# A change to a kernel

A Trainium2 kernel in raw Bass. Each change is traced through the code before it is run; then its result is given, and at the end why.

## The inputs

From the reference program:

~~~python
D_MODEL = 1024
BATCH = 1
SEQ = 128
DEPTH = 1
DEC_BATCH = 1
DEC_SEQ = 512
PAST_LEN = 128
GRID_W = 64
HEAD_DIM = 64
A_HEADS = 8
A_KV_HEADS = 2
A_WINDOW = 128
A_BLOCK = 128
B_HEADS = 8
NA_ROWS = 8
NA_COLS = 16
D_FF = -(-8 * D_MODEL // (3 * 256)) * 256
ROPE_BASE = 10000.0
RMS_EPS = 1e-6
NEG = -1e30
A_Q = A_HEADS * HEAD_DIM
A_KV = A_KV_HEADS * HEAD_DIM
B_W = B_HEADS * HEAD_DIM
D_IN = A_Q + 2 * A_KV + 3 * B_W + 2 * D_MODEL
SPLITS = [A_Q, A_Q + A_KV, A_Q + 2 * A_KV, A_Q + 2 * A_KV + B_W,
          A_Q + 2 * A_KV + 2 * B_W, A_Q + 2 * A_KV + 3 * B_W,
          A_Q + 2 * A_KV + 3 * B_W + D_MODEL]
kernel_name = "hybrid_dit_window_natten_prefix_step"
_drawn_inputs = setup_inputs
def setup_inputs(seed: int = 0) -> dict:
    key = jax.random.key(seed)
    ks = jax.random.split(key, 26)
    f32 = jnp.float32
    nrm = lambda k, s: jax.random.normal(k, s, dtype=f32)
    return {
        "x_prompt": nrm(ks[0], (BATCH, SEQ, D_MODEL)),
        "x_sample": nrm(ks[1], (DEC_BATCH, DEC_SEQ, D_MODEL)),
        "cache_a_k": nrm(ks[2], (DEC_BATCH, DEPTH, PAST_LEN, A_KV_HEADS, HEAD_DIM)),
        "cache_a_v": nrm(ks[3], (DEC_BATCH, DEPTH, PAST_LEN, A_KV_HEADS, HEAD_DIM)),
        "cache_b_k": nrm(ks[4], (DEC_BATCH, DEPTH, PAST_LEN, B_HEADS, HEAD_DIM)),
        "cache_b_v": nrm(ks[5], (DEC_BATCH, DEPTH, PAST_LEN, B_HEADS, HEAD_DIM)),
        "c": nrm(ks[6], (DEC_BATCH, D_MODEL)),
        "c_ctx": nrm(ks[7], (D_MODEL,)),
        "w_ada": nrm(ks[8], (DEPTH, D_MODEL, 6 * D_MODEL)) * (0.5 * D_MODEL ** -0.5),
        "b_ada": nrm(ks[9], (DEPTH, 6 * D_MODEL)) * 0.02,
        "g_attn": 1.0 + 0.05 * nrm(ks[10], (DEPTH, D_MODEL)),
        "w_in": nrm(ks[11], (DEPTH, D_MODEL, D_IN)) * D_MODEL ** -0.5,
        "q_norm_a": 1.0 + 0.05 * nrm(ks[12], (DEPTH, HEAD_DIM)),
        "k_norm_a": 1.0 + 0.05 * nrm(ks[13], (DEPTH, HEAD_DIM)),
        "q_norm_b": 1.0 + 0.05 * nrm(ks[14], (DEPTH, HEAD_DIM)),
        "k_norm_b": 1.0 + 0.05 * nrm(ks[15], (DEPTH, HEAD_DIM)),
        "sink_a": nrm(ks[16], (DEPTH, A_HEADS)),
        "rpb_b": 0.1 * nrm(ks[17], (DEPTH, B_HEADS, 2 * NA_ROWS - 1, 2 * NA_COLS - 1)),
        "w_out_a": nrm(ks[18], (DEPTH, A_Q, D_MODEL)) * A_Q ** -0.5,
        "w_out_b": nrm(ks[19], (DEPTH, B_W, D_MODEL)) * B_W ** -0.5,
        "w_o": nrm(ks[20], (DEPTH, D_MODEL, D_MODEL)) * D_MODEL ** -0.5,
        "g_ffn": 1.0 + 0.05 * nrm(ks[21], (DEPTH, D_MODEL)),
        "w_gate": nrm(ks[22], (DEPTH, D_MODEL, D_FF)) * D_MODEL ** -0.5,
        "w_up": nrm(ks[23], (DEPTH, D_MODEL, D_FF)) * D_MODEL ** -0.5,
        "w_down": nrm(ks[24], (DEPTH, D_FF, D_MODEL)) * D_FF ** -0.5,
    }
def setup_inputs(seed=0):
    import zlib
    import numpy as np
    out = dict(_drawn_inputs(seed))
    spreads = {}
    factors = {'cache_a_k': 7.559,
     'cache_a_v': 6.153,
     'cache_b_k': 5.789,
     'cache_b_v': 4.335,
     'q_norm_a': 8.0,
     'q_norm_b': 8.0,
     'sink_a': 64.0,
     'rpb_b': 8.0,
     'g_ffn': 3.932}
    for name, (base, spread) in spreads.items():
        noise = np.random.default_rng([zlib.crc32(name.encode()), seed]).standard_normal(out[name].shape)
        drawn = base * np.exp(spread * noise) if base else spread * noise
        out[name] = __import__('jax').numpy.asarray(drawn.astype(out[name].dtype))
    for name, factor in factors.items():
        out[name] = (out[name] * factor).astype(out[name].dtype)
    return out
~~~

## The kernel

This version passes the check below. Parts that the changes do not touch are left out, as marked.

~~~python
import numpy as np
import concourse.bass as bass
from concourse import mybir
from contextlib import ExitStack, contextmanager
P = 128
D_MODEL, D_FF = 1024, 2816
CTX, LAT = 128, 512
T = CTX + LAT
TH = T // 2
KT = D_MODEL // P
GRID_W, HD = 64, 64
ROWS = LAT // GRID_W
# ... lines 13 to 15 left out
BIG = 3.0e38
# ... lines 17 to 20 left out
RING = 4
N_QKV = 18
U_GATE = N_QKV
N_GATE = 8
N_GATE_ATT = 7
U_OUT = U_GATE + N_GATE
U_MERGE = U_OUT + 4
U_WO = U_MERGE + 12
U_FFN = U_WO + KT
FF_PARTS = [8, 8, 6]
N_UNITS = U_FFN + sum(2 * f + KT for f in FF_PARTS)
SHIFT1, SCALE1, GATE1, SHIFT2, SCALE2, GATE2 = range(6)
# ... lines 33 to 36 left out
V_BADA, V_GATTN, V_GFFN, V_GAIN, V_SINK, N_VEC = 0, 48, 56, 64, 68, 76
C_IDENT, C_HEADS, C_ONE, C_COS, C_SIN, C_MASK, N_CONST = 0, 128, 130, 131, 643, 1155, 1667
QA, KA, QB, KB, VA_T, VB_T = 0, 4, 5, 9, 13, 14
N_STAT = 13
STAT_COLS = 10
class Chain:
    def __init__(self, eng, sem):
        self.eng, self.sem, self.n, self.loop = eng, sem, 0, 0
    def mark(self, ins):
        ins.then_inc(self.sem, 1)
        self.n += 1
    def wait(self):
        self.eng.wait_ge(self.sem, self.n + self.loop)
# ... lines 50 to 58 left out
def hybrid_dit_program(nc, x_t, c_t, c_row, w_scale1, w_ada, w_main, vecs, consts, cache_ka,
# ... lines 60 to 62 left out
    ds = bass.ds
    ctx = ExitStack()
    with ctx:
        def sb(name, shape, dt=F32, scope=ctx):
            return scope.enter_context(nc.sbuf_tensor(name, shape, dt))
        def sem(name):
            return ctx.enter_context(nc.semaphore(name))
        vec = sb("vec", [P, N_VEC])
        cst = sb("cst", [P, C_COS])
        mod = sb("mod", [P, 48 * 2])
# ... lines 73 to 78 stand in the diff
        csilu = sb("csilu", [P, 4 * KT * 2])
        stat_sd = sb("stat_sd", [P, N_STAT * STAT_COLS])
        stat_r = sb("stat_r", [P, N_STAT * STAT_COLS])
        x = sb("x", [P, KT * T])
        stage = sb("stage", [P, RING, 1024])
        w_hi = sb("w_hi", [P, RING, 1024], F32R)
        w_lo = sb("w_lo", [P, RING, 1024], F32R)
        h_hi = sb("h_hi", [P, KT, T], F32R)
        h_lo = sb("h_lo", [P, KT, T], F32R)
# ... lines 88 to 102 stand in the diff
        ta, tb = scr_tile(0), scr_tile(1)
        ft = [scr_tile(4), scr_tile(5)]
        fp = [scr_tile(6), scr_tile(7)]
        with ExitStack() as s1:
            qk = sb("qk", [P, N_STAT, T], scope=s1)
# ... lines 108 to 121 left out
            cbc, junk = bb_flat[:, 0:2048], bb_flat[:, 2048:3072]
            ada1_st = ([qk[:, :, :].rearrange("p a t -> p (a t)")[:, i * 1024:(i + 1) * 1024] for i in range(8)]
                       + [vf[:, :, :].rearrange("p a t -> p (a t)")[:, i * 1024:(i + 1) * 1024] for i in range(2)])
        with ExitStack() as s2:
            y_hi = sb("y_hi", [P, KT, T], F32R, scope=s2)
            y_lo = sb("y_lo", [P, KT, T], F32R, scope=s2)
            m_hi = sb("m_hi", [P, KT, T], F32R, scope=s2)
            m_lo = sb("m_lo", [P, KT, T], F32R, scope=s2)
        ps = ctx.enter_context(nc.psum_tensor("ps", [P, 8, 512], F32))
        ident, heads1, one1 = cst[:, C_IDENT:C_IDENT + P], cst[:, C_HEADS:C_HEADS + 2], cst[:, C_ONE:C_ONE + 1]
        BC = [KA] + list(range(QB, QB + 4)) + list(range(KB, KB + 4))
        def slot_ps(s):
            return ps[:, 2 * s:2 * s + 2, 0:TH]
# ... lines 135 to 141 stand in the diff
        bias_in = [sem(f"bias_in{i}") for i in range(4)]
        ada1_in = [sem(f"ada1_in{i}") for i in range(ADA1_SLOTS)]
        ada2_in = [sem(f"ada2_in{i}") for i in range(ADA2_SLOTS)]
        cbc_in = sem("cbc_in")
# ... lines 146 to 148 left out
        eps_set = sem("eps_set")
        c_tanh = sem("c_tanh")
        c_ready = sem("c_ready")
        ada_pe = sem("ada_pe")
        ada_dve = sem("ada_dve")
        mod1 = sem("mod1")
# ... lines 155 to 160 stand in the diff
        hi_done, lo_done, pe_unit = sem("hi_done"), sem("lo_done"), sem("pe_unit")
        act_read = sem("act_read")
        dve_read = sem("dve_read")
        qsq_done, ss_done, stat_sqrt, stat_ready = (sem(n) for n in ("qsq_done", "ss_done", "stat_sqrt", "stat_ready"))
# ... lines 165 to 171 left out
        cb_tanh, cbc_ready, m32_done, mhi_done, m_ready = (sem(n) for n in ("cb_tanh", "cbc_ready", "m32_done", "mhi_done", "m_ready"))
# ... lines 173 to 232 left out
        def load_x(eng, k):
            eng.dma_start(x[:, k * T:(k + 1) * T], x_t[:, k, :]).then_inc(x_in[k], 16)
        block = ctx.enter_context(nc.Block())
        @block.sync
        def _(sp):
            def load_unit(u, slot):
                sp.dma_start(stage[:, slot, :], w_main[u, :, :]).then_inc(stage_in[slot], 16)
            def load_pair(k):
                for m, src in enumerate((w_scale1[k, :, :], w_ada[k, :, :])):
                    slot = (2 * k + m) % ADA1_SLOTS
# ... lines 243 to 289 left out
            with sp.Fori(0, n4) as i:
                for j in range(RING):
                    u = U_WO + j
                    sp.wait_ge(lo_done, i * RING + (u - RING + 1))
                    sp.dma_start(stage[:, u % RING, :], w_main[ds(i * RING + u, 1), :, :].rearrange("a p n -> p (a n)")
                                 ).then_inc(stage_in[u % RING], 16)
            for u in range(U_WO + n4 * RING, N_UNITS):
                load_next(u)
            for n in range(KT):
                sp.wait_ge(y_done, n + 1)
                sp.dma_start(y_t[:, n, :], x[:, n * T:(n + 1) * T]).then_inc(out_y, 16)
            sp.wait_ge(out_kv, 64)
            sp.wait_ge(out_y, 16 * KT)
# ... lines 303 to 309 stand in the diff
                    pool.wait_ge(bc_done, i - 3)
                r = stat_r[:, tile * STAT_COLS:(tile + 1) * STAT_COLS].unsqueeze(2).to_broadcast([P, STAT_COLS, HD])
                nc.gpsimd.tensor_copy(r_wide[i % 4].rearrange("p (c d) -> p c d", d=HD), r).then_inc(wide_done, 1)
        @block.scalar
        def _(act):
            own = Chain(act, act_own)
            def split_hi(u, slot):
# ... lines 317 to 365 stand in the diff
                act.dma_start(dst, src).then_inc(cache_in, 16)
            split_hi(3, 3)
            for u in range(N_QKV):
                slot = u % 3 if u < VB_T else u % 2
# ... lines 370 to 378 stand in the diff
                    fn, kw, dst = ACT.Copy, {}, vf[:, u - VA_T, :]
                if u <= KA or u == VA_T:
                    act.activation(halves(dst), src[:, :, 0:TH], fn, **kw).then_inc(act_read, 1)
                else:
                    act.activation(dst[:, 0:CTX], src[:, 0, 0:CTX], fn, **kw)
                    r0 = (TH - CTX) // GRID_W
                    act.activation(grid_cols(dst)[:, 0:r0, :],
                                   src[:, 0, CTX:TH].rearrange("p (r c) -> p r c", c=GRID_W), fn, **kw)
                    act.activation(grid_cols(dst)[:, r0:ROWS, :],
                                   src[:, 1, 0:TH].rearrange("p (r c) -> p r c", c=GRID_W), fn, **kw).then_inc(act_read, 1)
                split_hi(u + RING, u % RING)
                if u == VA_T:
                    act.wait_ge(ss_done, N_STAT)
                    act.activation(stat_sd[:, :], ps[:, 7, 0:N_STAT * STAT_COLS], ACT.Sqrt, bias=eps,
                                   scale=1.0 / HD).then_inc(stat_sqrt, 1)
# ... lines 394 to 411 left out
            def exps(r):
# ... lines 413 to 417 left out
                ins = act.activation(e_sb[r % 2][:, lo:hi], s_neg[r % 2][:, lo:hi], ACT.Exp,
                                     bias=nmax[:, r % 4:r % 4 + 1], scale=-1.0, accum_out=rsum[:, r % 4:r % 4 + 1])
                if mixer == "A":
                    head = V_SINK + t + 4 * hh
                    ins = act.activation(esink[:, r % 4:r % 4 + 1], vec[:, head:head + 1], ACT.Exp,
                                         bias=nmax[:, r % 4:r % 4 + 1])
# ... lines 424 to 427 left out
            def copy_pt(r):
# ... lines 429 to 432 left out
                whole = sum(n == P for _, n, _ in parts) * P
# ... lines 434 to 457 left out
            for n in range(KT):
                if n < 4:
                    u, merged = U_OUT + n, gates[2 * n]
                else:
                    u, merged = U_MERGE + 3 * (n - 4), ta
                    for m, dst in ((0, ta), (1, tb)):
                        act.wait_ge(pe_unit, u + 1)
                        if n > 4:
                            act.wait_ge(m_ready, n)
                        act.activation(halves(dst), slot_ps(m), ACT.Tanh, scale=0.5).then_inc(act_read, 1)
                        split_hi(u + RING, u % RING)
                        u += 1
                act.wait_ge(pe_unit, u + 1)
# ... lines 471 to 485 stand in the diff
                    for j in range(2):
                        s = 2 * j
                        act.wait_ge(pe_unit, i * 4 + (u0 + 2 * j + 1))
                        act.activation(halves(ft[j]), slot_ps(s), ACT.Tanh, scale=0.5).then_inc(tanh_done, 1)
                        split_hi(i * 4 + (u0 + 2 * j + RING), (u0 + 2 * j) % RING)
                        act.wait_ge(pe_unit, i * 4 + (u0 + 2 * j + 2))
                        split_hi(i * 4 + (u0 + 2 * j + 1 + RING), (u0 + 2 * j + 1) % RING)
                        act.wait_ge(a32_done, i * 2 + (f0 + j + 1))
                        act.activation(y_hi[:, ds(i * 2 + j, 1), :].rearrange("p a t -> p (a t)"), fp[j],
                                       ACT.Copy).then_inc(ahi_done, 1)
# ... lines 496 to 498 left out
                with act.Fori(0, turns) as i:
                    for j in range(4):
                        act.wait_ge(pe_unit, i * 4 + (u0 + j + 1))
                        split_hi(i * 4 + (u0 + j + RING), (u0 + j) % RING)
                u0 += KT
        @block.vector
        def _(dve):
            own = Chain(dve, dve_own)
            def split_lo(u, slot):
# ... lines 508 to 525 stand in the diff
            own.wait()
            dve.tensor_scalar(csilu[:, 2 * KT:4 * KT], csilu[:, 2 * KT:4 * KT], 0.5, None, ALU.mult).then_inc(c_ready, 1)
            dve.wait_ge(cb_tanh, 1)
# ... lines 529 to 547 stand in the diff
                    dve.wait_ge(ada_dve, n)
                ins = dve.tensor_tensor_reduce(out=unit if v else junk, in0=unit, in1=cbc[:, v * 1024:(v + 1) * 1024],
                                               scale=1.0, scalar=vec[:, V_BADA + tile:V_BADA + tile + 1],
                                               op0=ALU.mult, op1=ALU.add, accum_out=mod[:, 2 * tile + v:2 * tile + v + 1])
                if v:
                    ins.then_inc(ada_dve, 1)
            def ada2_part(a, v):
# ... lines 555 to 577 stand in the diff
                own.mark(dve.stream_shuffle(rope_s, lat, [(i + 16) % 32 for i in range(32)]))
                own.wait()
                own.mark(dve.tensor_tensor(rope_m, rope_s, sin[:, :], ALU.mult))
                own.mark(dve.tensor_tensor(lat, lat, cos[:, :], ALU.mult))
                own.wait()
                dve.tensor_tensor(lat, lat, rope_m, ALU.add).then_inc(rope_done, 1)
            def use_broadcast(i, tile, m):
                dve.wait_ge(bc_done, 3 * (i // 3) + 3)
                dst = qk[:, tile, :]
                dve.tensor_tensor(dst[:, 0:CTX], dst[:, 0:CTX], ps[:, 7, m * P:(m + 1) * P], ALU.mult)
                if tile == KA:
                    ins = dve.tensor_tensor(dst[:, CTX:T], dst[:, CTX:T], ps[:, 4 + m, :], ALU.mult)
                else:
                    ins = dve.tensor_tensor(grid_cols(dst), grid_cols(dst),
# ... lines 592 to 620 left out
            def negate_scores(r):
# ... lines 622 to 624 left out
                if mixer == "A":
                    col = (QA + t) * STAT_COLS + 2 * blk + hh
                    head = t + 4 * hh
                    add, scale, init = amask[:, lo:hi], stat_r[:, col:col + 1], nsink[:, head:head + 1]
                else:
                    if blk and not hh:
                        dve.wait_ge(bias_in[blk - 1], 16 * (t + 1))
                    add, scale, init = bb[:, max(blk - 1, 0), hh, lo:hi], -1.0, BIG
# ... lines 633 to 651 left out
            def take_output(r):
# ... lines 653 to 660 left out
                else:
                    w = P // ROWS
                    dst = y[:, CTX:T].rearrange("p (r c) -> p r c", r=ROWS)[:, :, (blk - 1) * w:blk * w]
# ... lines 664 to 670 left out
            for r in range(N_RB):
# ... lines 672 to 677 left out
                if ada2_sum(r):
                    ada2_part(*ada2_sum(r))
                    if ada2_sum(r) == (N_ADA2 - 1, 1):
                        dve.wait_ge(ada_dve, KT + N_ADA2)
                        dve.memset(bb[:, :, :, 0:128], 0.0).then_inc(bb_zero, 1)
                        for v in range(2):
                            at = 2 * KT * SCALE2 + v
                            ins = dve.scalar_tensor_tensor(out=gain[:, 16 + v:32:2], in0=mod[:, at:at + 2 * KT - 1:2],
# ... lines 686 to 696 left out
            for n in range(KT):
                if n < 4:
                    u, ga, gb, s = U_OUT + n, gates[2 * n], gates[2 * n + 1], (0, 2)[n % 2]
                    read = U_GATE + N_GATE
                else:
                    u, ga, gb, s = U_MERGE + 3 * (n - 4), ta, tb, 2
                    read = U_GATE + N_GATE + 2 * (n - 3)
# ... lines 704 to 706 left out
                dve.wait_ge(act_read, read)
                dve.wait_ge(pe_unit, u + 1)
                for dst, slot in ((ga, s), (gb, s + 1)):
                    ins = dve.scalar_tensor_tensor(out=halves(dst), in0=halves(dst), scalar=1.0, in1=slot_ps(slot),
                                                   op0=ALU.add, op1=ALU.mult)
                ins.then_inc(dve_read, 1)
                dve.wait_ge(dve_read, n + 1)
                dve.tensor_tensor(ga, ga, gb, ALU.add).then_inc(m32_done, 1)
                split_lo(u + RING, u % RING)
# ... lines 716 to 723 stand in the diff
                    dst = x[:, ds(n * T + t0, b - a)]
                    ins = dve.scalar_tensor_tensor(out=dst, in0=ps[:, 2 * slot + half, a:b], scalar=mod[:, ds(g + kind, 1)],
# ... lines 726 to 741 stand in the diff
                    for j in range(2):
                        s = 2 * j
                        dve.wait_ge(tanh_done, i * 2 + (f0 + j + 1))
                        own.mark(dve.scalar_tensor_tensor(out=halves(ft[j]), in0=halves(ft[j]), scalar=1.0, in1=slot_ps(s),
                                                          op0=ALU.add, op1=ALU.mult))
                        split_lo(i * 4 + (u0 + 2 * j + RING), (u0 + 2 * j) % RING)
                        dve.wait_ge(pe_unit, i * 4 + (u0 + 2 * j + 2))
                        own.wait()
                        dve.scalar_tensor_tensor(out=halves(fp[j]), in0=slot_ps(s + 1), scalar=0.5, in1=halves(ft[j]),
                                                 op0=ALU.mult, op1=ALU.mult).then_inc(a32_done, 1)
# ... lines 752 to 769 left out
        def _(pe):
            def k_products(out, w_slot, wk, r_hi, r_lo, rk, start, stop):
                w = slice(wk * P, (wk + 1) * P)
                for n, (wt, rt) in enumerate(((w_hi, r_hi), (w_hi, r_lo), (w_lo, r_hi))):
                    for half in range(2):
                        ins = pe.matmul(out[:, half, :], wt[:, w_slot, w], rt[:, rk, half * TH:(half + 1) * TH],
                                        start=start and n == 0, stop=stop and n == 2)
                return ins
            def unit(slot, w_slot, r_hi, r_lo, nk=KT, before=None):
                for k in range(nk):
                    if before:
# ... lines 781 to 797 stand in the diff
                    before(k)
                    for s, w in zip(slots, w_slots):
                        ins = k_products(slot_ps(s), w, k, r_hi, r_lo, k, k == 0, k == nk - 1)
                        if k == nk - 1:
                            ins.then_inc(pe_unit, 1)
            def scale1(k):
                slot = 2 * k % ADA1_SLOTS
                pe.wait_ge(ada1_in[slot], 16 * (1 + 2 * k // ADA1_SLOTS))
                if k >= 2:
                    pe.wait_ge(mod1, k - 1)
                for j in range(KT):
# ... lines 809 to 816 stand in the diff
            pe.wait_ge(lo_done, 3)
            for k in range(KT):
                if k + 1 < KT:
                    scale1(k + 1)
                pe.wait_ge(h_ready, k + 1)
                for u in range(3):
                    ins = k_products(slot_ps(u), u, k, h_hi, h_lo, k, k == 0, k == KT - 1)
                    if k == KT - 1:
                        ins.then_inc(pe_unit, 1)
            def tile_stats(i):
# ... lines 827 to 833 stand in the diff
                if rnd:
                    pe.wait_ge(bc_used, 3 * rnd)
                else:
                    pe.wait_ge(act_read, VA_T - 1)
                for m in range(3):
                    i = 3 * rnd + m
                    pe.wait_ge(wide_done, i + 1)
                    for c in range(5):
# ... lines 842 to 855 stand in the diff
                    broadcasts(u - VB_T)
            for i in range(5):
                pe.wait_ge(act_read, VA_T + i + 1)
# ... lines 859 to 863 left out
                src = vf[:, i, :]
# ... lines 865 to 926 left out
            for n in range(KT):
# ... lines 928 to 933 left out
                else:
                    u, s = U_MERGE + 3 * (n - 4), 2
                    for m in range(2):
                        pe.wait_ge(lo_done, u + 1)
                        if n == 4:
                            pe.wait_ge(dve_read, 3)
                        else:
                            pe.wait_ge(act_read, U_GATE + N_GATE + 2 * (n - 5) + m + 1)
                        unit(m, u % RING, h_hi, h_lo).then_inc(pe_unit, 1)
                        u += 1
                    pe.wait_ge(dve_read, n)
                pe.wait_ge(lo_done, u + 1)
                for k in range(KT):
                    if n == 0:
                        pe.wait_ge(y_ready, k + 1)
                    ins = k_products(slot_ps(s + k // 4), u % RING, k, y_hi, y_lo, k, k % 4 == 0, k % 4 == 3)
# ... lines 950 to 975 stand in the diff
                    for j in range(2):
                        f = i * 2 + (2 * skip + j)
                        for m in range(2):
                            pe.wait_ge(lo_done, i * 4 + (u0 + 4 * skip + 2 * j + m + 1))
                            if m == 0:
                                if part == 0:
                                    pe.wait_ge(a32_done, f - 1)
                                else:
                                    pe.wait_ge(dve_read, read - 2 + 2 * j)
                                    pe.wait_ge(a32_done, i * 2 + (f0 + j - 1))
                            unit(2 * j + m, (u0 + 2 * j + m) % RING, h_hi, h_lo).then_inc(pe_unit, 1)
# ... lines 987 to 1008 left out
def _main_units(w_in, w_out_a, w_out_b, w_o, w_gate, w_up, w_down):
# ... lines 1010 to 1020 left out
    gate, up, f0 = _tiles(w_gate), _tiles(w_up), 0
# ... lines 1022 to 1026 left out
def _constants(dtype):
    out = np.zeros((P, N_CONST), dtype)
    tok = np.arange(LAT)
    half = HD // 4
# ... lines 1031 to 1095 left out
        args.append(nc.dram_tensor(name, v.shape, mybir.dt.from_np(v.dtype), kind="ExternalInput").ap())
    for name, shape in outs.items():
        args.append(nc.dram_tensor(name, shape, mybir.dt.from_np(f), kind="ExternalOutput").ap())
# ... lines 1099 to 1105 left out
~~~

## The check

Each version is built for the chip and then run in the instruction-level simulator with its race detector on. The run must end, and the outputs must be finite and agree with the reference within bounds. A version can fail by a data race, a semaphore race, a deadlock, NaN or inf, wrong values, a read of memory that it has not written, or a refusal by the build. The simulator fills memory that was never written with NaN and refuses most reads of bytes that still belong to an earlier tile.

## Change 1, to the kernel above

~~~diff
--- before.py
+++ after.py
@@ -73,6 +73,7 @@
         gain = sb("gain", [P, 2 * KT * 2])
         small = sb("small", [P, 64])
         eps, rms_sd, rms_r = small[:, 0:1], small[:, 1:6], small[:, 6:11]
+        rms2_sd, rms2_r = small[:, 40:46], small[:, 46:52]
         nsink = small[:, 11:19]
         nmax, rsum, esink, tot, rinv = (small[:, 20 + 4 * i:24 + 4 * i] for i in range(5))
         scale_b = sb("scale_b", [P, KT])
@@ -88,15 +89,17 @@
         scr = sb("scr", [P, 10 * T])
         def scr_tile(i):
             return scr[:, i * T:(i + 1) * T]
-        sq = [scr_tile(0), scr_tile(1)]
-        acc, rbc = scr_tile(2), scr_tile(3)
+        sq = [scr_tile(i) for i in (0, 1, 2, 4)]
+        rbc = scr_tile(3)
         xn = [scr_tile(4), scr_tile(5)]
         h32 = [scr_tile(6), scr_tile(7)]
+        sq2 = [scr[:, i * TH:(i + 1) * TH] for i in range(4)]
+        acc = scr_tile(2)
         s_neg = [scr[:, i * 512:(i + 1) * 512] for i in (0, 1)]
         e_sb = [scr[:, i * 512:(i + 1) * 512] for i in (2, 3)]
         p_sb = [scr[:, i * 512:(i + 1) * 512] for i in (4, 5)]
         pt_sb = [scr[:, i * 512:(i + 1) * 512] for i in (6, 7)]
-        qsq = [scr[:, 4096 + i * T:4096 + (i + 1) * T] for i in (0, 1)]
+        qsq = [scr[:, 4096 + i * T:4096 + (i + 1) * T] for i in range(3)]
         rope_s, rope_m = scr[:, 0:512], scr[:, 512:1024]
         r_wide = [scr[:, 1024 + i * T:1024 + (i + 1) * T] for i in range(4)]
         cb_t = scr[:, 3200:5248]
@@ -135,7 +138,7 @@
         def halves(tile):
             return tile.rearrange("p (a b) -> p a b", a=2)
         consts_in = sem("consts_in")
-        c_in = sem("c_in")
+        c_in, cst_in = sem("c_in"), sem("cst_in")
         x_in = [sem(f"x_in{i}") for i in range(KT)]
         cache_in = sem("cache_in")
         stage_in = [sem(f"stage_in{i}") for i in range(RING)]
@@ -155,6 +158,7 @@
         mod2 = sem("mod2")
         sq_done = sem("sq_done")
         sum_done = sem("sum_done")
+        x1_done, sum2_done, wo_half = sem("x1_done"), sem("sum2_done"), sem("wo_half")
         rms_ss, rms_sqrt, rms_rec, rms_bc, rbc_done = (sem(n) for n in
                                                        ("rms_ss", "rms_sqrt", "rms_rec", "rms_bc", "rbc_done"))
         xn_done, h32_done, hhi_done, h_ready = (sem(n) for n in ("xn_done", "h32_done", "hhi_done", "h_ready"))
@@ -303,7 +307,6 @@
         @block.gpsimd
         def _(pool):
             nc.gpsimd.memset(eps, RMS_EPS).then_inc(eps_set, 1)
-            nc.gpsimd.memset(acc, 0.0).then_inc(eps_set, 1)
             pool.wait_ge(stat_ready, 1)
             for i, tile in enumerate(BC):
                 if i >= 4:
@@ -317,49 +320,49 @@
                 use = (u - slot) * (16 // RING) + 16
                 act.wait_ge(stage_in[slot], use)
                 act.activation(w_hi[:, slot, :], stage[:, slot, :], ACT.Copy).then_inc(hi_done, 1)
-            def rms(r):
-                act.wait_ge(eps_set, 1)
-                act.wait_ge(rms_ss, r + 1)
-                act.activation(rms_sd, ps[:, 7, 0:5], ACT.Sqrt, bias=eps, scale=1.0 / D_MODEL).then_inc(rms_sqrt, 1)
-                act.wait_ge(rms_bc, r + 1)
-                act.activation(rbc[:, CTX:T], ps[:, 6, :], ACT.Copy)
-                act.activation(rbc[:, 0:CTX], ps[:, 7, 0:CTX], ACT.Copy).then_inc(rbc_done, 1)
-            def modulate(r):
-                if r:
-                    act.wait_ge(mod2, 1)
-                shift = (SHIFT1, SHIFT2)[r] * KT
-                for k in range(KT):
-                    act.wait_ge(xn_done, KT * r + k + 1)
-                    if not r:
-                        act.wait_ge(mod1, k + 1)
-                    if k >= 2:
-                        act.wait_ge(h_ready, KT * r + k - 1)
-                    for kind, cols in ((0, slice(0, CTX)), (1, slice(CTX, T))):
-                        g, s = (r * KT + k) * 2 + kind, (shift + k) * 2 + kind
-                        ins = act.activation(h32[k % 2][:, cols], xn[k % 2][:, cols], ACT.Identity,
-                                             bias=mod[:, s:s + 1], scale=gain[:, g:g + 1])
-                    ins.then_inc(h32_done, 1)
-                    act.wait_ge(h32_done, KT * r + k + 1)
-                    act.activation(h_hi[:, k, :], h32[k % 2], ACT.Copy).then_inc(hhi_done, 1)
+            def h_tile(n, k, norm, cols):
+                act.wait_ge(xn_done, n + 1)
+                if n % KT >= 2:
+                    act.wait_ge(h_ready, n - 1)
+                shift = (SHIFT1, SHIFT2)[norm] * KT
+                for kind, part in ((0, slice(0, CTX)), (1, slice(max(cols.start, CTX), cols.stop))):
+                    if cols.start >= CTX and not kind:
+                        continue
+                    g, s = (norm * KT + k) * 2 + kind, (shift + k) * 2 + kind
+                    ins = act.activation(h32[k % 2][:, part], xn[k % 2][:, part], ACT.Identity,
+                                         bias=mod[:, s:s + 1], scale=gain[:, g:g + 1])
+                ins.then_inc(h32_done, 1)
+                act.wait_ge(h32_done, n + 1)
+                act.activation(h_hi[:, k, cols], h32[k % 2][:, cols], ACT.Copy).then_inc(hhi_done, 1)
             act.dma_start(csilu[:, 0:2 * KT], c_t).then_inc(c_in, 16)
+            act.dma_start(cst[:, :], consts[:, 0:C_COS]).then_inc(cst_in, 16)
+            load_x(act, 1)
+            load_x(act, 3)
             act.dma_start(cbc, c_row.partition_broadcast(P)).then_inc(cbc_in, 16)
+            load_x(act, 5)
+            load_x(act, 7)
             act.dma_start(vec[:, :], vecs).then_inc(consts_in, 16)
-            act.dma_start(cst[:, :], consts[:, 0:C_COS]).then_inc(consts_in, 16)
-            for k in range(1, KT, 2):
-                load_x(act, k)
             act.wait_ge(c_in, 16)
             act.activation(csilu[:, 2 * KT:4 * KT], csilu[:, 0:2 * KT], ACT.Tanh, scale=0.5).then_inc(c_tanh, 1)
-            act.wait_ge(cbc_in, 16)
-            act.activation(cb_t, cbc, ACT.Tanh, scale=0.5).then_inc(cb_tanh, 1)
             for k in range(KT):
+                if k == 4:
+                    act.wait_ge(cbc_in, 16)
+                    act.activation(cb_t, cbc, ACT.Tanh, scale=0.5).then_inc(cb_tanh, 1)
                 act.wait_ge(x_in[k], 16)
-                if k >= 2:
-                    act.wait_ge(sum_done, k - 1)
-                act.activation(sq[k % 2], x[:, k * T:(k + 1) * T], ACT.Square).then_inc(sq_done, 1)
-            rms(0)
+                if k >= 4:
+                    act.wait_ge(sum_done, k - 3)
+                act.activation(sq[k % 4], x[:, k * T:(k + 1) * T], ACT.Square).then_inc(sq_done, 1)
+            act.wait_ge(eps_set, 1)
+            act.wait_ge(sum_done, KT)
+            act.activation(rms_sd, ps[:, 0:5, 0], ACT.Sqrt, bias=eps, scale=1.0 / D_MODEL).then_inc(rms_sqrt, 1)
             for u in range(3):
                 split_hi(u, u)
-            modulate(0)
+            act.wait_ge(rms_bc, 1)
+            act.activation(rbc[:, CTX:T], ps[:, 6, :], ACT.Copy)
+            act.activation(rbc[:, 0:CTX], ps[:, 7, 0:CTX], ACT.Copy).then_inc(rbc_done, 1)
+            for k in range(KT):
+                act.wait_ge(mod1, k + 1)
+                h_tile(k, k, 0, slice(0, T))
             for dst, src in ((cos[:, :], consts[:, C_COS:C_COS + LAT]), (sin[:, :], consts[:, C_SIN:C_SIN + LAT]),
                              (amask[:, :], consts[:, C_MASK:C_MASK + 512]), (cka[:, :], cache_ka), (cva[:, :], cache_va),
                              (ckb[:, :, :], cache_kb), (cvb[:, :], cache_vb)):
@@ -370,9 +373,9 @@
                 act.wait_ge(pe_unit, u + 1)
                 src = ps[:, 2 * slot:2 * slot + 2, :]
                 if u < VA_T:
-                    if u >= 2:
-                        act.wait_ge(ss_done, u - 1)
-                    act.activation(halves(qsq[u % 2]), src[:, :, 0:TH], ACT.Square).then_inc(qsq_done, 1)
+                    if u >= 3:
+                        act.wait_ge(ss_done, u - 2)
+                    act.activation(halves(qsq[u % 3]), src[:, :, 0:TH], ACT.Square).then_inc(qsq_done, 1)
                     col = V_GAIN + (0 if u < KA else 1 if u == KA else 2 if u < KB else 3)
                     fn, kw, dst = ACT.Identity, dict(scale=vec[:, col:col + 1]), qk[:, u, :]
                 else:
@@ -471,15 +474,53 @@
                 split_hi(u + RING, u % RING)
                 act.wait_ge(m32_done, n + 1)
                 act.activation(m_hi[:, n, :], merged, ACT.Copy, scale=0.5).then_inc(mhi_done, 1)
-            with act.Fori(0, 2) as i:
-                for j in range(4):
-                    act.wait_ge(pe_unit, i * 4 + (U_WO + j + 1))
-                    split_hi(i * 4 + (U_WO + j + RING), (U_WO + j) % RING)
-                    act.wait_ge(dve_read, i * 4 + (KT + j + 1))
-                    act.wait_ge(sum_done, i * 4 + (KT + j - 1))
-                    act.activation(sq[j % 2], x[:, ds((i * 4 + j) * T, T)], ACT.Square).then_inc(sq_done, 1)
-            rms(1)
-            modulate(1)
+            for j in range(4):
+                act.wait_ge(pe_unit, U_WO + j + 1)
+                split_hi(U_WO + j + RING, (U_WO + j) % RING)
+                act.wait_ge(dve_read, KT + j + 1)
+                if j >= 2:
+                    act.wait_ge(sum2_done, j - 1)
+                act.activation(scr_tile(j % 2), x[:, j * T:(j + 1) * T], ACT.Square).then_inc(sq_done, 1)
+            def square_half(half, n):
+                i = 4 * half + n - 4
+                act.wait_ge(x1_done, i + 1)
+                act.wait_ge(sum2_done, 4 + i - 3 if half else 2 + (i + 2) // 2)
+                act.activation(sq2[i % 4], x[:, n * T + half * TH:n * T + (half + 1) * TH], ACT.Square).then_inc(sq_done, 1)
+            def root(half):
+                act.wait_ge(rms_ss, 1 + half)
+                bank, c = half, 3 * half
+                act.activation(rms2_sd[:, c:c + 2], ps[:, bank, 0:2], ACT.Sqrt, bias=eps, scale=1.0 / D_MODEL)
+                act.activation(rms2_sd[0:TH - 2 * P, c + 2:c + 3], ps[0:TH - 2 * P, bank, 2:3], ACT.Sqrt,
+                               bias=eps[0:TH - 2 * P, :], scale=1.0 / D_MODEL).then_inc(rms_sqrt, 1)
+            def spread(half):
+                act.wait_ge(rms_bc, 2 + half)
+                act.activation(rbc[:, half * TH:(half + 1) * TH], ps[:, 2 + half, 0:TH], ACT.Copy).then_inc(rbc_done, 1)
+            def split_ffn(u):
+                act.wait_ge(pe_unit, u - RING + 1)
+                split_hi(u, u % RING)
+            def h_half(half, ks):
+                for k in ks:
+                    h_tile(KT * (1 + half) + k, k, 1, slice(half * TH, (half + 1) * TH))
+            for n in range(4, KT):
+                square_half(0, n)
+            act.wait_ge(mod2, 1)
+            root(0)
+            split_ffn(U_FFN)
+            spread(0)
+            h_half(0, (0, 1, 2))
+            split_ffn(U_FFN + 1)
+            square_half(1, 4)
+            h_half(0, (3, 4))
+            square_half(1, 5)
+            h_half(0, (5,))
+            split_ffn(U_FFN + 2)
+            h_half(0, (6, 7))
+            square_half(1, 6)
+            square_half(1, 7)
+            split_ffn(U_FFN + 3)
+            root(1)
+            spread(1)
+            h_half(1, range(KT))
             u0, f0 = U_FFN, 0
             for part, nf in enumerate(FF_PARTS):
                 with act.Fori(0, nf // 2) as i:
@@ -508,18 +549,13 @@
                 dve.wait_ge(hi_done, u + 1)
                 dve.tensor_tensor(w_lo[:, slot, :], stage[:, slot, :], w_hi[:, slot, :].bitcast(F32),
                                   ALU.subtract).then_inc(lo_done, 1)
-            def rms_scale(r):
-                dve.wait_ge(rms_sqrt, r + 1)
-                dve.reciprocal(rms_r, rms_sd).then_inc(rms_rec, 1)
-            def rms_apply(r):
-                dve.wait_ge(rbc_done, r + 1)
-                for k in range(KT + 1):
-                    if k < KT:
-                        dve.tensor_tensor(xn[k % 2], x[:, k * T:(k + 1) * T], rbc, ALU.mult).then_inc(xn_done, 1)
-                    if k:
-                        dve.wait_ge(hhi_done, KT * r + k)
-                        dve.tensor_tensor(h_lo[:, k - 1, :], h32[(k - 1) % 2], h_hi[:, k - 1, :].bitcast(F32),
-                                          ALU.subtract).then_inc(h_ready, 1)
+            def x_scaled(n, k, cols):
+                dve.tensor_tensor(xn[k % 2][:, cols], x[:, k * T + cols.start:k * T + cols.stop], rbc[:, cols],
+                                  ALU.mult).then_inc(xn_done, 1)
+            def h_low(n, k, cols):
+                dve.wait_ge(hhi_done, n + 1)
+                dve.tensor_tensor(h_lo[:, k, cols], h32[k % 2][:, cols], h_hi[:, k, cols].bitcast(F32),
+                                  ALU.subtract).then_inc(h_ready, 1)
             dve.wait_ge(c_tanh, 1)
             own.mark(dve.scalar_tensor_tensor(out=csilu[:, 2 * KT:4 * KT], in0=csilu[:, 2 * KT:4 * KT], scalar=1.0,
                                               in1=csilu[:, 0:2 * KT], op0=ALU.add, op1=ALU.mult))
@@ -529,19 +565,12 @@
             own.mark(dve.scalar_tensor_tensor(out=cbc, in0=cb_t, scalar=1.0, in1=cbc, op0=ALU.add, op1=ALU.mult))
             own.wait()
             own.mark(dve.tensor_scalar(cbc, cbc, 0.5, None, ALU.mult))
-            dve.wait_ge(consts_in, 32)
+            dve.wait_ge(consts_in, 16)
             dve.tensor_scalar(nsink, vec[:, V_SINK:V_SINK + 8], -1.0, None, ALU.mult)
             bias1 = V_BADA + SCALE1 * KT
             own.mark(dve.tensor_scalar(scale_b[:, :], vec[:, bias1:bias1 + KT], 1.0, None, ALU.add))
-            dve.wait_ge(eps_set, 2)
-            for k in range(KT):
-                dve.wait_ge(sq_done, k + 1)
-                if k:
-                    dve.wait_ge(sum_done, k)
-                dve.tensor_tensor(acc, acc, sq[k % 2], ALU.add).then_inc(sum_done, 1)
-            rms_scale(0)
-            for u in range(3):
-                split_lo(u, u)
+            dve.wait_ge(rms_sqrt, 1)
+            dve.reciprocal(rms_r, rms_sd).then_inc(rms_rec, 1)
             own.wait()
             def ada_sum(n, tile, unit, v):
                 if n and not v:
@@ -555,23 +584,25 @@
                 if not v:
                     dve.wait_ge(ada2_in[ada2_slot(a)], ada2_arrived(a))
                 ada_sum(KT + a, 2 * KT + a, ada2_unit(a), v)
+            whole = slice(0, T)
             for k in range(KT + 1):
                 if k < KT:
                     slot = (2 * k + 1) % ADA1_SLOTS
                     dve.wait_ge(ada1_in[slot], 16 * (1 + 2 * k // ADA1_SLOTS))
                     ada_sum(k, k, ada1_st[slot], 0)
                     ada_sum(k, k, ada1_st[slot], 1)
+                if k == 0:
+                    for u in range(3):
+                        split_lo(u, u)
                 if k:
-                    dve.wait_ge(hhi_done, k)
-                    dve.tensor_tensor(h_lo[:, k - 1, :], h32[(k - 1) % 2], h_hi[:, k - 1, :].bitcast(F32),
-                                      ALU.subtract).then_inc(h_ready, 1)
+                    h_low(k - 1, k - 1, whole)
                 if k < KT:
                     dve.wait_ge(ada_pe, k + 1)
                     dve.tensor_scalar(gain[:, 2 * k:2 * k + 2], ps[:, 6 + k % 2, 0:2], scale_b[:, k:k + 1],
                                       vec[:, V_GATTN + k:V_GATTN + k + 1], ALU.add, ALU.mult).then_inc(mod1, 1)
                     if not k:
                         dve.wait_ge(rbc_done, 1)
-                    dve.tensor_tensor(xn[k % 2], x[:, k * T:(k + 1) * T], rbc, ALU.mult).then_inc(xn_done, 1)
+                    x_scaled(k, k, whole)
             split_lo(3, 3)
             def rope(tile):
                 lat = qk[:, tile, CTX:T]
@@ -716,8 +747,6 @@
                 dve.wait_ge(mhi_done, n + 1)
                 dve.scalar_tensor_tensor(out=m_lo[:, n, :], in0=ga, scalar=0.5, in1=m_hi[:, n, :].bitcast(F32),
                                          op0=ALU.mult, op1=ALU.subtract).then_inc(m_ready, 1)
-            own.mark(dve.memset(acc, 0.0))
-            own.wait()
             def add_gated(n, slot, gate):
                 g = (gate * KT + n) * 2
                 for half, a, b, t0, kind in ((0, 0, CTX, 0, 0), (0, CTX, TH, CTX, 1), (1, 0, TH, TH, 1)):
@@ -726,16 +755,70 @@
                                                    in1=dst, op0=ALU.mult, op1=ALU.add)
                 return ins
             dve.wait_ge(xr_in, 16)
-            with dve.Fori(0, 2) as i:
-                for j in range(4):
-                    split_lo(i * 4 + (U_WO + j + RING), (U_WO + j) % RING)
-                    dve.wait_ge(pe_unit, i * 4 + (U_WO + j + 1))
-                    add_gated(i * 4 + j, j, GATE1).then_inc(dve_read, 1)
-                    dve.wait_ge(sq_done, i * 4 + (KT + j + 1))
-                    dve.wait_ge(sum_done, i * 4 + (KT + j))
-                    dve.tensor_tensor(acc, acc, sq[j % 2], ALU.add).then_inc(sum_done, 1)
-            rms_scale(1)
-            rms_apply(1)
+            for j in range(4):
+                split_lo(U_WO + j + RING, (U_WO + j) % RING)
+                dve.wait_ge(pe_unit, U_WO + j + 1)
+                add_gated(j, j, GATE1).then_inc(dve_read, 1)
+                dve.wait_ge(sq_done, KT + j + 1)
+                if j == 1:
+                    dve.tensor_tensor(acc, scr_tile(0), scr_tile(1), ALU.add).then_inc(sum2_done, 2)
+                elif j > 1:
+                    dve.wait_ge(sum2_done, j)
+                    dve.tensor_tensor(acc, acc, scr_tile(j % 2), ALU.add).then_inc(sum2_done, 1)
+            def add_half(half, n):
+                slot = n - 4
+                dve.wait_ge(*((pe_unit, U_WO + n + 1) if half else (wo_half, n - 3)))
+                for t0, t1, kind in (((0, CTX, 0), (CTX, TH, 1)) if not half else ((0, TH, 1),)):
+                    at = n * T + half * TH
+                    g = (GATE1 * KT + n) * 2 + kind
+                    dst = x[:, at + t0:at + t1]
+                    ins = dve.scalar_tensor_tensor(out=dst, in0=ps[:, 2 * slot + half, t0:t1], scalar=mod[:, g:g + 1],
+                                                   in1=dst, op0=ALU.mult, op1=ALU.add)
+                ins.then_inc(x1_done, 1)
+            def sum_half(half, n):
+                i = 4 * half + n - 4
+                dve.wait_ge(sq_done, KT + 4 + i + 1)
+                dve.wait_ge(sum2_done, 4 + i)
+                a = acc[:, half * TH:(half + 1) * TH]
+                dve.tensor_tensor(a, a, sq2[i % 4], ALU.add).then_inc(sum2_done, 1)
+            def inverse(half):
+                dve.wait_ge(rms_sqrt, 2 + half)
+                c = 3 * half
+                dve.reciprocal(rms2_r[:, c:c + 2], rms2_sd[:, c:c + 2])
+                dve.reciprocal(rms2_r[0:TH - 2 * P, c + 2:c + 3], rms2_sd[0:TH - 2 * P, c + 2:c + 3]).then_inc(rms_rec, 1)
+            def h_half(half, ks):
+                for k in ks:
+                    n = KT * (1 + half) + k
+                    if k < KT:
+                        x_scaled(n, k, slice(half * TH, (half + 1) * TH))
+                    if k:
+                        h_low(n - 1, k - 1, slice(half * TH, (half + 1) * TH))
+            add_half(0, 4)
+            for n in range(5, KT):
+                add_half(0, n)
+                sum_half(0, n - 1)
+            sum_half(0, 7)
+            inverse(0)
+            add_half(1, 4)
+            split_lo(U_FFN, U_FFN % RING)
+            dve.wait_ge(rbc_done, 2)
+            h_half(0, (0, 1, 2, 3))
+            split_lo(U_FFN + 1, (U_FFN + 1) % RING)
+            add_half(1, 5)
+            sum_half(1, 4)
+            h_half(0, (4, 5))
+            add_half(1, 6)
+            sum_half(1, 5)
+            h_half(0, (6,))
+            split_lo(U_FFN + 2, (U_FFN + 2) % RING)
+            h_half(0, (7, 8))
+            sum_half(1, 6)
+            add_half(1, 7)
+            sum_half(1, 7)
+            split_lo(U_FFN + 3, (U_FFN + 3) % RING)
+            inverse(1)
+            dve.wait_ge(rbc_done, 3)
+            h_half(1, range(KT + 1))
             u0, f0, read = U_FFN, 0, 2 * KT
             for part, nf in enumerate(FF_PARTS):
                 with own.fori(nf // 2, 2) as i:
@@ -781,17 +864,20 @@
                         before(k)
                     ins = k_products(slot_ps(slot), w_slot, k, r_hi, r_lo, k, k == 0, k == nk - 1)
                 return ins
-            def rms_stats(r):
-                pe.wait_ge(sum_done, KT * (r + 1))
-                pe.wait_ge(consts_in, 32)
-                for c in range(5):
-                    ins = pe.matmul(ps[:, 7, c:c + 1], acc[:, c * P:(c + 1) * P], one1, start=True, stop=True)
+            def rms2_stats(half):
+                pe.wait_ge(sum2_done, 4 * (half + 2))
+                for c in range(3):
+                    n = min(P, TH - c * P)
+                    at = half * TH + c * P
+                    ins = pe.matmul(ps[0:n, half, c:c + 1], acc[:, at:at + n], one1, start=True, stop=True)
                 ins.then_inc(rms_ss, 1)
-            def rms_broadcast(r):
-                pe.wait_ge(rms_rec, r + 1)
-                for c in (1, 2, 3, 4, 0):
-                    out = ps[:, 7, 0:P] if c == 0 else ps[:, 6, (c - 1) * P:c * P]
-                    ins = pe.matmul(out, rms_r[:, c:c + 1].to_broadcast([P, P]), ident, start=True, stop=True)
+            def rms2_broadcast(half):
+                pe.wait_ge(rms_rec, 2 + half)
+                for c in range(3):
+                    n = min(P, TH - c * P)
+                    ins = pe.matmul(ps[:, 2 + half, c * P:c * P + n],
+                                    rms2_r[0:n, 3 * half + c:3 * half + c + 1].to_broadcast([n, P]),
+                                    ident[0:n, 0:n], start=True, stop=True)
                 ins.then_inc(rms_bc, 1)
             def pair(slots, w_slots, r_hi, r_lo, nk, before):
                 for k in range(nk):
@@ -809,8 +895,17 @@
                     ins = pe.matmul(ps[:, 6 + k % 2, 0:2], ada1_st[slot][:, j * P:(j + 1) * P],
                                     csilu[:, 2 * KT + 2 * j:2 * KT + 2 * j + 2], start=j == 0, stop=j == KT - 1)
                 ins.then_inc(ada_pe, 1)
-            rms_stats(0)
-            rms_broadcast(0)
+            pe.wait_ge(cst_in, 16)
+            for k in range(KT):
+                pe.wait_ge(sq_done, k + 1)
+                for c in range(5):
+                    ins = pe.matmul(ps[:, c, 0:1], sq[k % 4][:, c * P:(c + 1) * P], one1, start=k == 0, stop=k == KT - 1)
+                ins.then_inc(sum_done, 1)
+            pe.wait_ge(rms_rec, 1)
+            for c in (1, 2, 3, 4, 0):
+                out = ps[:, 7, 0:P] if c == 0 else ps[:, 6, (c - 1) * P:c * P]
+                ins = pe.matmul(out, rms_r[:, c:c + 1].to_broadcast([P, P]), ident, start=True, stop=True)
+            ins.then_inc(rms_bc, 1)
             pe.wait_ge(c_ready, 1)
             pe.wait_ge(rbc_done, 1)
             scale1(0)
@@ -827,7 +922,7 @@
                 pe.wait_ge(qsq_done, i + 1)
                 for c in range(5):
                     at = i * STAT_COLS + 2 * c
-                    ins = pe.matmul(ps[:, 7, at:at + 2], qsq[i % 2][:, c * P:(c + 1) * P], heads1, start=True, stop=True)
+                    ins = pe.matmul(ps[:, 7, at:at + 2], qsq[i % 3][:, c * P:(c + 1) * P], heads1, start=True, stop=True)
                 ins.then_inc(ss_done, 1)
             def broadcasts(rnd):
                 pe.wait_ge(stat_ready, 1)
@@ -842,14 +937,15 @@
                         out = ps[:, 7, m * P:(m + 1) * P] if c == 0 else ps[:, 4 + m, (c - 1) * P:c * P]
                         ins = pe.matmul(out, r_wide[i % 4][:, c * P:(c + 1) * P], ident, start=True, stop=True)
                     ins.then_inc(bc_done, 1)
-            pe.wait_ge(mod1, KT)
-            tile_stats(0)
-            tile_stats(1)
             for u in range(3, N_QKV):
                 slot = u % 3 if u < VB_T else u % 2
                 pe.wait_ge(lo_done, u + 1)
                 pe.wait_ge(act_read, u - 2 if u < VB_T else u - 1)
                 unit(slot, u % RING, h_hi, h_lo).then_inc(pe_unit, 1)
+                if u == 3:
+                    pe.wait_ge(mod1, KT)
+                    tile_stats(0)
+                    tile_stats(1)
                 if u - 1 < N_STAT:
                     tile_stats(u - 1)
                 if VB_T <= u < N_QKV - 1:
@@ -950,26 +1046,48 @@
                 ins.then_inc(pe_unit, 1)
             m_arrives = lambda k: pe.wait_ge(m_ready, k + 1)
             pe.wait_ge(act_read, U_GATE + N_GATE + 8)
-            with pe.Fori(0, 2) as i:
-                pe.wait_ge(lo_done, i * 4 + (U_WO + 2))
-                pe.wait_ge(dve_read, i * 4 + (KT - 2))
-                pair((0, 1), (U_WO % RING, (U_WO + 1) % RING), m_hi, m_lo, KT, m_arrives)
-                for j in (2, 3):
-                    pe.wait_ge(lo_done, i * 4 + (U_WO + j + 1))
-                    pe.wait_ge(dve_read, i * 4 + (KT + j - 1 if j == 3 else KT))
-                    unit(j, (U_WO + j) % RING, m_hi, m_lo).then_inc(pe_unit, 1)
-            pe.wait_ge(dve_read, 2 * KT)
-            rms_stats(1)
-            rms_broadcast(1)
-            u0, f0, read = U_FFN, 0, 2 * KT
-            pe.wait_ge(lo_done, u0 + 4)
-            pe.wait_ge(rbc_done, 2)
-            for k in range(KT):
-                pe.wait_ge(h_ready, KT + k + 1)
-                for s in range(4):
-                    ins = k_products(slot_ps(s), (u0 + s) % RING, k, h_hi, h_lo, k, k == 0, k == KT - 1)
-                    if k == KT - 1:
+            pe.wait_ge(lo_done, U_WO + 2)
+            pe.wait_ge(dve_read, KT)
+            pair((0, 1), (U_WO % RING, (U_WO + 1) % RING), m_hi, m_lo, KT, m_arrives)
+            for j in (2, 3):
+                pe.wait_ge(lo_done, U_WO + j + 1)
+                unit(j, (U_WO + j) % RING, m_hi, m_lo).then_inc(pe_unit, 1)
+            def half_unit(slot, half, u, r_hi, r_lo, before=None, middle=None):
+                for k in range(KT):
+                    if before:
+                        before(k)
+                    w = slice(k * P, (k + 1) * P)
+                    for n, (wt, rt) in enumerate(((w_hi, r_hi), (w_hi, r_lo), (w_lo, r_hi))):
+                        ins = pe.matmul(ps[:, 2 * slot + half, 0:TH], wt[:, u % RING, w],
+                                        rt[:, k, half * TH:(half + 1) * TH],
+                                        start=k == 0 and n == 0, stop=k == KT - 1 and n == 2)
+                    if middle and k == 3:
+                        middle()
+                return ins
+            for half in range(2):
+                for j in range(4):
+                    if not half:
+                        pe.wait_ge(lo_done, U_WO + 4 + j + 1)
+                        pe.wait_ge(dve_read, KT + j + 1)
+                    middle = None
+                    if half and j == 1:
+                        middle = lambda: (pe.wait_ge(x1_done, 2), rms2_broadcast(0))
+                    ins = half_unit(j, half, U_WO + 4 + j, m_hi, m_lo, middle=middle)
+                    ins.then_inc(pe_unit if half else wo_half, 1)
+                    if half and j == 0:
+                        rms2_stats(0)
+            u0, f0, read = U_FFN, 0, KT + 4
+            for half in range(2):
+                for j in range(4):
+                    if not half:
+                        pe.wait_ge(lo_done, U_FFN + j + 1)
+                    before = (lambda k: pe.wait_ge(h_ready, KT * (1 + half) + k + 1)) if j == 0 else None
+                    middle = (lambda: rms2_stats(1)) if not half and j == 0 else None
+                    ins = half_unit(j, half, U_FFN + j, h_hi, h_lo, before, middle)
+                    if half:
                         ins.then_inc(pe_unit, 1)
+                    elif j == 0:
+                        rms2_broadcast(1)
             for part, nf in enumerate(FF_PARTS):
                 turns, skip = (nf // 2 - 1, 1) if part == 0 else (nf // 2, 0)
                 with pe.Fori(0, turns) as i:
~~~

### Trace

1. Hunks in order.
 - `small` 40:46 and 46:52 become `rms2_sd`/`rms2_r`.
 - `sq` gets four tiles (0, 1, 2, 4), `sq2` gets four 320-column pieces over 0:1280, and `qsq` gets three tiles.
 - Semaphores `cst_in`, `x1_done`, `sum2_done` and `wo_half` are added.
 - Pool's memset of `acc` goes.
 - ACT: `rms`/`modulate` become an inline first norm, `h_tile`, and half-wise squares, roots and spreads.
 - ACT's `qsq` wait moves to `u - 2`.
 - DVE: the `acc` sum of the first norm goes, WO is split into four whole units and four in halves, and `acc` is summed with `sum2_done`.
 - PE: the first norm accumulates in banks 0-4, `tile_stats(0)` and `(1)` move after unit 3, and WO and the first FFN units run by halves. PE's `read` becomes `KT + 4`.

2. Spaces. The five 4-column fields of `small` end at 20+20=40, so 40:52 is free of printed names, inside 64. In `scr`, T=640: `sq[3]` is 2560:3200 and `cb_t` starts at 3200. `acc` is 1280:1920, `rbc` 1920:2560, `xn` 2560:3840, `h32` 3840:5120. `qsq[2]` is 5376:6016, below 6400. `qsq[0]` overlaps `h32`, but ACT writes it after `pe_unit` 1, which needs `h_ready` 8.

3. First norm. ACT writes `sq[k % 4]` and from k=4 waits `sum_done, k - 3`: k=4 waits 1, k=7 waits 4, the right tile each time. PE waits `cst_in` 16, then `sq_done, k + 1`, and adds into column 0 of banks 0-4, start only at k=0, one group per bank. ACT reads `ps[:, 0:5, 0]` after `sum_done` 8. PE next writes bank 0 only after `rbc_done` 1, later than that read. `cb_tanh` at k=4 needs only its DMA, so no cycle arises.

4. DVE side. It waits `rms_sqrt` 1, takes the reciprocal, and runs `ada_sum(0,...)`. At k=0 it then runs `split_lo` 0..2, whose `hi_done` comes from ACT before ACT waits `rms_bc`. PE `scale1(0)` waits `rbc_done` 1, so banks 6 and 7 are free of ACT's reads. `consts_in` now reaches only 16; the printed waiter asks 16. PE's constants use `cst_in`. `eps_set` reaches 1 and 1 is asked.

5. Does moving `tile_stats` block? Unit 3 needs `act_read` 1; ACT at u=0 has no `ss_done` wait. ACT u=2 has none either; u=3 waits `ss_done` 1, given after unit 3. Tile u-3 is the former holder of `qsq[u % 3]`. At u=13 `tile_stats(12)` runs before ACT's `ss_done` 13. The `mod1` KT wait still precedes the first write of bank 7 by `tile_stats`.

6. WO, first four. DVE's `dve_read` goes 9..12. ACT squares into tiles 0, 1, 0, 1. At j=1 DVE sums both with an increment of 2. ACT j=2 waits 1 and j=3 waits 2, both met by that sum. DVE j=2 waits 2 and makes 3; j=3 makes 4. The writes over `ta`/`tb` follow `pe_unit`, which needs `m_ready` 8. Is an increment of 2 legal? The Trainium skill's overview page lists increments of 1 for compute semaphores; it does not describe what an instruction's update field accepts beyond that. This stays a small risk.

7. Halves of n=4..7. `square_half(0,n)`: i=0,1 wait `sum2_done` 3 (tile 0 read), i=2,3 wait 4 (tile 1 read). Half 1: i=4 waits 5, i=7 waits 8, each the sum that read `sq2[i % 4]`. `sum_half` waits `sq_done` 13..20 and `sum2_done` 4..11; both engines keep the same i order. `x1_done` runs 1..8.

8. PSUM in WO. Half 0 writes banks 0, 2, 4, 6 after `dve_read` 9..12; half 1 writes 1, 3, 5, 7. `rms2_stats(0)` waits `sum2_done` 8, so `add_half(0,4)` has read bank 0. `rms2_broadcast(0)` writes bank 2 after `x1_done` 2, while the open group sits in bank 3: another bank, no cleared bits. `rms2_stats(1)` writes bank 1 after 12 with the open group in bank 0. `rms2_broadcast(1)` writes bank 3, read by `add_half(1,5)` earlier. FFN half 1 in bank 1 waits `h_ready` 17, after root and spread. The last chunk is 64 wide: output `[64,1]`, then lhsT `[64,128]` with `ident[0:64, 0:64]`; the rows above 64 are never read.

9. Cross-order of ACT and DVE.
 - DVE `inverse(0)` needs ACT `root(0)`, which needs PE after half 1, j=0. The next adds need `pe_unit` 47.
 - DVE `h_half(0,(0..3))` needs `hhi_done` 11, which ACT's (0,1,2) gives.
 - ACT `square_half(1,4)` has x1=5 from before. `split_ffn(U_FFN+1)` needs `pe_unit` 48, and PE is not held by it.
 - DVE `sum_half(1,4)` has `sq_done` 17. Then `h_low(3)` and `(4)` match ACT's (3,4), with `h_ready` 10 and 11.
 - ACT `square_half(1,5)` needs x1=6, given before DVE's (4,5).
 - `h_low(5)` matches ACT's (5,); `split_lo(U_FFN+2)` follows ACT's split.
 - `sum_half(1,6)` needs x1=7, given. `add_half(1,7)` gives 8 before `sum_half(1,7)`.
 - ACT splits U_FFN+3 before `root(1)`, and DVE does the low part before `inverse(1)`. PE meets sum2=12 without needing unit 3's weights. No cycle.

10. Reuse of `xn` and `h32`. `x_scaled(k)` follows `h_low(k-2)`, which waited for ACT's hi copy. For n=16, `h_tile` skips the `h_ready` wait, but `xn_done` 17 comes after `h_low` 14 and 15 in DVE's strict FIFO, and `rms_rec` 3 stands between. x half 1 is read after `rbc_done` 3, a chain containing `x1_done` 8. This closes DVE's own read after write.

11. Weights. `split_ffn` waits `pe_unit` u-3, given only by half 1, so no half still reads the slot. FFN likewise increments `pe_unit` only in half 1.

12. `read`. `dve_read` is now 12 after WO, not 16. PE has `KT + 4`, consistent. DVE keeps `read` at `2 * KT` in an unchanged line, and any uses would lie in left-out lines. If DVE waits on the previous part's update of the same x tile, the threshold is read-8+n+1=9+n against 12+n reached: no hang. If it waits on the immediately preceding one, 16+n would never come. The printed lines do not show which, so this is a risk and not a finding.

13. Weighing. No printed line gives a fault. What remains is the increment of 2 and DVE's stale `read`. The riskiest new access is the broadcast into bank 2 inside unit 47's group, closed by `pe.wait_ge(x1_done, 2)`. The forecast is a pass.

Verdict before the run: it passes the check (chance of passing: 77 in 100).

### Result

The version passed the check.

## Why change 1 passed

A near version deadlocked:

~~~text
DeadlockException: Deadlock detected!
simulate(): machine quiescent with 54 timeline(s) still parked — deadlock:
  core 0 I-1271: parked on SemWait { wait: SyncWait { sync_type: semaphore, id: 151, ant_name: Some("rms_ss"), wait_mode: sem_ge_imm, wait_value: Some(2), wait_reg: None }, receive_overhead_ns: 8 }
  core 0 I-2932: parked on SemWait { wait: SyncWait { sync_type: semaphore, id: 152, ant_name: Some("rms_sqrt"), wait_mode: sem_ge_imm, wait_value: Some(2), wait_reg: None }, receive_overhead_ns: 7 }
[cut]
~~~

From that version to this one:

~~~diff
--- before.py
+++ after.py
@@ -488,5 +488,5 @@
                 act.activation(sq2[i % 4], x[:, n * T + half * TH:n * T + (half + 1) * TH], ACT.Square).then_inc(sq_done, 1)
             def root(half):
-                act.wait_ge(rms_ss, 2 + half)
+                act.wait_ge(rms_ss, 1 + half)
                 bank, c = half, 3 * half
                 act.activation(rms2_sd[:, c:c + 2], ps[:, bank, 0:2], ACT.Sqrt, bias=eps, scale=1.0 / D_MODEL)
~~~

The easiest place to break was the `rms_ss` count. The removed `rms_stats(0)` gave its first increment. The new first norm sums in PSUM and ends with `ins.then_inc(sum_done, 1)`, so only `rms2_stats(0)` and `rms2_stats(1)` still raise `rms_ss`, to 1 and 2. The line that keeps it right is `act.wait_ge(rms_ss, 1 + half)`. The neighbouring semaphores differ: the first norm still raises `rms_sqrt`, `rms_rec` and `rms_bc` once, so `2 + half` is right for them.

The near version had `act.wait_ge(rms_ss, 2 + half)`. `root(0)` then asked for 2 with only 1 given. The second increment needs `pe.wait_ge(sum2_done, 4 * (half + 2))`, which is 12. DVE cannot reach 12, because `inverse(0)` comes before every `sum_half(1, ...)` and waits for `rms_sqrt` 2, which `root(0)` gives. The message prints both ends: a wait on `rms_ss` for 2, and a wait on `rms_sqrt` for 2. It names no engine, but in the printed code only ACT's `root(0)` waits on `rms_ss` for 2 and only DVE's `inverse(0)` waits on `rms_sqrt` for 2. The deciding rule, that a wait is met only if enough increments can come before it, comes from the code; the message confirms the stall.

The trace in hindsight. Step 9 came nearest to the deciding place: it put `root(0)` behind the PE work after half 1, j=0, and found the engines' order free of cycles. It did not count `rms_ss`, whose two increments moved from one per norm to one per half of the second norm, so the `1 + half` wait stayed unchecked. The recounts of `sum2_done`, `sq_done`, `x1_done` and `pe_unit` hold.

The result settles step 6's doubt for this check: the increment of 2 builds and runs in the simulator; on a chip it is not run. Step 12 rested on left-out lines for DVE's `read`; the pass shows that nothing hangs there in this test.

To carry over. When a change removes one producer of a semaphore that two phases shared, recount every remaining increment of each semaphore in that chain separately, and compare each wait's threshold with its own count, since neighbours such as `rms_ss` and `rms_sqrt` may now differ by one.
